# A change to a kernel

A Trainium2 kernel in Tile for eight cores. Each change is traced through the code before it is run; then its result is given, and at the end why.

## The inputs

From the reference program:

~~~python
D_MODEL = 1024
BATCH = 1
SEQ = 512
DEPTH = 2
GRID_W = 64
CTX_LEN = 256
D_MIX = D_MODEL
HEAD_DIM = 64
D_ATT = D_MIX // 4
D_RWKV = D_MIX // 4
D_POOL = D_MIX // 4
D_FOUR = D_MIX - D_ATT - D_RWKV - D_POOL
N_Q_HEADS = D_ATT // HEAD_DIM
N_KV_HEADS = 2
D_KV = N_KV_HEADS * HEAD_DIM
N_RWKV_HEADS = D_RWKV // HEAD_DIM
POOL_WINDOWS = (2, 4, 8, 16)
N_POOL_GROUPS = 4
POOL_GROUP = D_POOL // N_POOL_GROUPS
N_FOUR_GROUPS = 4
FOUR_GROUP = D_FOUR // N_FOUR_GROUPS
DECAY_RANK = 32
ICL_RANK = 32
GATE_RANK = 64
D_FF = 2816
Q_BLOCK = 128
ROPE_THETA = 10000.0
LN_EPS = 1e-5
QK_EPS = 1e-6
GN_EPS = 64e-5
N_SUB = 3
DEEPNORM_ALPHA = (2 * DEPTH) ** 0.25
DEEPNORM_BETA = (8 * DEPTH) ** -0.25
SPLIT_SIZES = (D_ATT, D_KV, D_KV, D_RWKV, D_RWKV, D_RWKV, D_RWKV, D_POOL, D_FOUR)
D_IN = D_ATT + 2 * D_KV + 4 * D_RWKV + D_POOL + D_FOUR
kernel_name = "hybrid_headgroup_dit_block"
F32 = jnp.float32
~~~

The reference program's inputs, by name, type and shape, before any split over the cores:

~~~text
x: bfloat16 [1, 512, 1024]
c: bfloat16 [1, 1024]
ctx: bfloat16 [1, 256, 1024]
c_ctx: bfloat16 [1024]
w_mod: bfloat16 [2, 1024, 9216]
b_mod: bfloat16 [2, 9216]
ln_g: bfloat16 [2, 3, 1024]
ln_b: bfloat16 [2, 3, 1024]
w_ffn_in: bfloat16 [2, 2, 1024, 5632]
w_ffn_out: bfloat16 [2, 2, 2816, 1024]
w_in: bfloat16 [2, 1024, 2048]
q_norm_g: bfloat16 [2, 64]
k_norm_g: bfloat16 [2, 64]
rwkv_mu: bfloat16 [2, 6, 256]
decay_w0: bfloat16 [2, 2, 256]
decay_w1: bfloat16 [2, 2, 256, 32]
decay_w2: bfloat16 [2, 2, 32, 256]
icl_a0: bfloat16 [2, 2, 256]
icl_a1: bfloat16 [2, 2, 256, 32]
icl_a2: bfloat16 [2, 2, 32, 256]
gate_g1: bfloat16 [2, 256, 64]
gate_g2: bfloat16 [2, 64, 256]
k_k: bfloat16 [2, 256]
k_a: bfloat16 [2, 256]
r_k: bfloat16 [2, 4, 64]
gn_g: bfloat16 [2, 256]
gn_b: bfloat16 [2, 256]
pool_w: bfloat16 [2, 4, 64, 64]
pool_scale: bfloat16 [2, 256]
fourier_w: bfloat16 [2, 256, 256]
w_out: bfloat16 [2, 1024, 1024]
~~~

## The kernel

This version passes the check below. Parts that the changes do not touch are left out, as marked.

~~~python
import math
import numpy as np
import concourse.bass as bass
from concourse import mybir
F32, F16, BF, I32 = mybir.dt.float32, mybir.dt.float16, mybir.dt.bfloat16, mybir.dt.int32
A, O, AX_X = mybir.ActivationFunctionType, mybir.AluOpType, mybir.AxisListType.X
G8 = [list(range(8))]
ALL, HEAD = ("core_a", "core_b", "hbm"), ("core_a", "core_b")
ALPHA = 4.0 ** 0.25
CDEC = -math.exp(-0.5)
YS = 1.0 / 64
PSB = {"F": 2, "D": 2, "Q": 2, "A": 2}
# ... lines 13 to 59 left out
        st, ic = (strict, incl) if d == 0 else (strict.T, incl.T)
# ... lines 61 to 77 left out
def kernel(tc, ins, outs):
    nc = tc.nc
    V, S, T, GP, SP = nc.vector, nc.scalar, nc.tensor, nc.gpsimd, nc.sync
# ... lines 81 to 93 left out
    from contextlib import ExitStack
    es = ExitStack()
    with es:
# ... lines 97 to 102 left out
        def ps(shape, dt=F32, tag="Q"):
            n = 1
            for q in shape[1:]:
                n *= q
            full = pp.tile([128, 512 if dt == F32 else 1024], dt, tag="ps" + tag, name="ps" + tag, bufs=PSB[tag])
            v = full[0:shape[0], 0:n]
            if len(shape) == 3:
                v = v.rearrange("p (a b) -> p a b", a=shape[1])
            elif len(shape) == 4:
                v = v.rearrange("p (a b c) -> p a b c", a=shape[1], b=shape[2])
            return v
# ... lines 114 to 133 left out
        class Arena:
# ... lines 135 to 139 left out
            def t(self, shape, dt, name, at=None):
# ... lines 141 to 150 left out
                nm = f"{name}_{uid[0]}"
# ... lines 152 to 291 left out
        def run(g):
            for _ in g:
                pass
# ... lines 295 to 314 left out
        def rsqrt(y, v, tmp):
# ... lines 316 to 318 left out
            for _ in range(2):
# ... lines 320 to 339 left out
        def post2(r, p, l, j, st, nxt):
# ... lines 341 to 350 left out
            if nxt is not None:
                gg, bb, _ = mods[nxt[0]]
# ... lines 353 to 366 left out
        def ffn_run(jobs, hooks={}, tail=(), fin=None, fill=(), pre={}):
            AA.reset()
            fb = [{"sl": [AA.t([128, 256], F32, "silu") for _ in range(2)], "act": AA.t([128, 3, 256], F16, "act"),
                   "snd": AA.t([128, 8, 8, 32], F16, "snd"), "rcv": AA.t([128, 8, 8, 32], F16, "rcv")} for _ in range(2)]
            def gu(i, m):
                l, j, st, _ = jobs[i]
# ... lines 373 to 382 left out
            def dn(i):
                l, j, st, _ = jobs[i]
                wd, bu, ga = wdn[l, j], fb[i % 2], mods[l][2]
                for k in range(8):
                    if k % 2 == 0:
                        py = ps([128, 2, 8, 32], tag="D")
# ... lines 389 to 397 left out
            def psum_(i):
                l, j, st, _ = jobs[i]
# ... lines 400 to 408 left out
            with tc.manual_schedule(engines=MAN):
                n = len(jobs)
                fills = list(fill)
                def step():
                    for f in list(fills):
                        if next(f, 1) == 1:
                            fills.remove(f)
                for i in range(n):
# ... lines 417 to 426 left out
                    next(d_)
                    if i:
                        p = stats(rs)
                    run(d_)
# ... lines 431 to 435 left out
                for g in fills:
                    run(g)
# ... lines 438 to 536 left out
        def mixer(l, last, nxt):
# ... lines 538 to 550 left out
            KD = {}
            for kind, nc_, tg in (("c", 2, "D"), ("l", 4, "F")):
# ... lines 553 to 559 left out
            kc, kl = KD["c"], KD["l"]
            pj = {}
            tb = {"tanh": None, "pre": None}
            def setup():
                V.memset(kc.zB[H0, :, 0:1], 0.0)
                V.memset(kc.zB[H1, :, 129:130], 0.0)
                V.memset(kl.zB[H0, :, 0:1], 0.0)
                V.memset(kl.zB[H1, :, 257:258], 0.0)
                for o in (kc, kl):
                    V.memset(o.p2p[:, 0:1], 0.0)
                    V.memset(o.p2p[:, 2 * o.N + 1:2 * o.N + 2], 0.0)
            def proj(st):
                hh = hT[st]
                o = kc if st == "c" else kl
# ... lines 574 to 606 left out
                if st == "b":
                    V.tensor_copy(kl.zB[H1, :, 0:1], kl.zB[H0, :, 256:257])
                    V.tensor_copy(kl.zB[H0, :, 257:258], kl.zB[H1, :, 1:2])
# ... lines 610 to 627 left out
            def projt(st):
                hh = hT[st]
                i0 = {"a": 0, "b": 2, "c": 4}[st]
                qk, vpf = at["qk"], at["vpf"]
                for i in (i0, i0 + 1):
                    p = ps([128, 320], tag="A")
                    for k in range(8):
                        T.matmul(p, hh[:, k, 128 * (i % 2):128 * (i % 2) + 128], W_[:, k, 0:320], start=k == 0, stop=k == 7)
                    V.tensor_copy(qk[:, i, :], p[:, 0:128])
                    S.copy(vpf[:, i, :], p[:, 128:320])
                    yield
            def qkprep(st):
                i0 = {"a": 0, "b": 2, "c": 4}[st]
                r = slice(2 * i0, 2 * i0 + 4)
                qk = at["qk"][:].rearrange("p i (q c) -> p (i q) c", q=2)[:, r]
                t1, t2, ss = at["qt1"][:, r], at["qt2"][:, r], at["ss"]
                GP.tensor_tensor(t2, qk, qk, O.mult)
                yield
                V.tensor_reduce(ss[:, 0, r], t2, AX_X, O.add)
                yield
                GP.tensor_tensor(t1, qk, d["gc"][:].rearrange("p i q c -> p (i q) c")[:, r], O.mult)
                sw = lambda a, e: a.rearrange("p a (i e) -> p a i e", e=2)[:, :, :, e]
                gs12 = d["gs"][:].rearrange("p i q c -> p (i q) c")[:, r]
                for e in range(2):
                    GP.tensor_tensor(sw(t2, e), sw(qk, 1 - e), sw(gs12, e), O.mult)
                GP.tensor_tensor(t1, t1, t2, O.add)
                ex(S.activation(ss[:, 1, r], ss[:, 0, r], A.Ln, scale=1.0 / 64, bias=eps_t[:, 1:2]))
                ex(S.activation(ss[:, 1, r], ss[:, 1, r], A.Exp, scale=-0.5))
                yield
                V.tensor_tensor(at["qk16"][:, r], t1, bc(ss[:, 1, r], 2, 64), O.mult)
                yield
                p = ps([128, 256], F16, tag="A")
                for i in range(2):
                    g_(T.transpose(p[0:64, 128 * i:128 * i + 128], at["qk16"][:, 2 * (i0 + i) + 1, :], eye[:]))
                yield
                S.copy(at["kT"][:, 128 * i0:128 * i0 + 256], p[0:64, :])
                yield
# ... lines 665 to 720 left out
            def gatebonus(o):
                kn, N = o.kind, o.N
                sendC = at["sendC"]
                if kn == "c" and last:
                    V.memset(sendC[0:64, :, :, 64:96], 0.0)
                    return
                r_, v_ = o.rkv[:, 0, :], o.rkv[:, 2, :]
                sg_ = RA.t([128, 2 * N], F16, "sg" + kn, RA.pos["s2" + kn])
                V.tensor_scalar(sg_[64:128, :], o.th[64:128, :], 0.5, 0.5, O.mult, O.add)
                p = ps([128, 2 * N], tag="Q")
                g_(T.matmul(p[0:64], d["w2"][64:128, :], sg_[64:128, :], start=True, stop=True))
                yield
                if kn == "l":
                    S.mul(sgt(sendC[0:64, :, 1, 0:64]), gst(p[0:64]), 0.5)
                else:
                    S.mul(sendC[0:64, :, 1, 64:96], st8(p[0:64]), 0.5)
                yield
                pr = RA.t([128, N], F16, "prod" + kn)
                V.tensor_tensor(pr[:], r_, o.kd[:], O.mult)
                p = ps([128, N], tag="Q")
                for hf in range(2):
                    g_(T.matmul(p[hrow(hf), :], d["rkb"][hrow(hf), :], pr[hrow(hf), :], start=True, stop=True))
                yield
                for hf in range(2):
                    if kn == "l":
                        V.tensor_tensor(sendC[0:64, :, 0, 32 * hf:32 * hf + 32], st8(p[hrow(hf), :]), st8(v_[hrow(hf), :]), O.mult)
                    else:
                        V.tensor_tensor(sendC[0:64, 4 * hf:4 * hf + 4, 0, 64:96], st4(p[hrow(hf), :]), st4(v_[hrow(hf), :]), O.mult)
                yield
            def gram(o):
# ... lines 751 to 787 left out
                o.TB = [[RA.t([128, 2, 2, 64], F16, f"TB{q}" + kn) for q in range(nq)] for _ in range(2)]
# ... lines 789 to 811 left out
            def gram2(o):
                n, tg, kn, cn = o.n, o.tg, o.kind, o.cn
                gt = "Q" if kn == "l" else "D"
# ... lines 815 to 858 left out
            def merges(o):
                n, tg, kn = o.n, o.tg, o.kind
                nq = n // 2
                o.TTf = RA.t([64, 2, n, 64], F16, "TTf" + kn)
                Yb = [RA.t([128, 2, 64], F16, f"Y{q}" + kn) for q in range(nq)]
                for lv in range(1, 6):
                    pys = []
                    for q in range(nq):
                        tb = o.TB[(lv - 1) % 2][q]
                        py = ps([128, 2, 64], tag=tg)
                        for c in range(2):
                            for hf in range(2):
                                rows = hrow(hf)
                                T.matmul(py[rows, c, :], o.LM[lv][rows, 2 * q + c, :], tb[rows, 0, c, :], start=True, stop=True)
                        pys.append(py)
                    yield
                    for q in range(nq):
                        S.copy(Yb[q][:], pys[q])
                    yield
                    pts = []
                    for q in range(nq):
                        tb, Y = o.TB[(lv - 1) % 2][q], Yb[q]
                        pt = ps([128, 2, 2, 64], tag=tg)
                        for w in ((1,) if lv == 5 else (0, 1)):
                            for c in range(2):
                                for hf in range(2):
                                    rows = hrow(hf)
                                    if w:
                                        T.matmul(pt[rows, 1, c, :], Y[rows, c, :], tb[rows, 1, c, :], start=True, stop=True)
                                    else:
                                        T.matmul(pt[rows, 0, c, :], tb[rows, 1, c, :], Y[rows, c, :], start=True, stop=True)
                        pts.append(pt)
                    yield
                    for q in range(nq):
                        tb, pt = o.TB[(lv - 1) % 2][q], pts[q]
                        if lv < 5:
                            V.tensor_tensor(o.TB[lv % 2][q][:], pt, tb[:], O.add)
                        else:
                            for hf in range(2):
                                V.tensor_tensor(o.TTf[:, hf, 2 * q:2 * q + 2, :], pt[hrow(hf), 1], tb[hrow(hf), 1], O.add)
                    yield
# ... lines 900 to 905 left out
            def trans(o):
                n, tg, kn = o.n, o.tg, o.kind
                TTff = o.TTf[:].rearrange("p h c k -> p (h c) k")
                m = 2 * n
                UVa, UVb = o.UVa, o.UVb
                W1a, W1b = RA.t([64, m, 64], F16, "W1a" + kn, RA.pos["AR" + kn]), RA.t([64, m, 64], F16, "W1b" + kn, RA.pos["AR" + kn] + 128 * m)
                for b in range(m // 4):
                    p = ps([128, 4, 2, 64], tag=tg)
                    sl = slice(4 * b, 4 * b + 4)
                    for q in range(4):
                        T.matmul(p[0:64, q], TTff[:, 4 * b + q, :], o.AXf[:, 4 * b + q, :], start=True, stop=True)
                    S.activation(W1a[:, sl, :], p[0:64, :, 0, :], A.Copy, scale=d0[0:64])
                    V.tensor_scalar(UVa[0:64, sl, :], p[0:64, :, 1, :], d0[0:64], None, O.mult)
                    S.activation(W1b[:, sl, :], p[0:64, :, 0, :], A.Copy, scale=d1[0:64])
                    V.tensor_scalar(UVb[0:64, sl, :], p[0:64, :, 1, :], d1[0:64], None, O.mult)
                    yield
                o.MT = MT = RA.t([64, m, 64], F32, "MT" + kn, RA.pos["zA" + kn])
                o.NN = NN = RA.t([64, m, 64], F32, "NN" + kn, RA.pos["q1" + kn])
                o.W1 = W1 = RA.t([64, m, 64], F16, "W1" + kn, RA.pos["Fc" + kn])
                for b in range(m // 4):
                    pm, pn = ps([128, 4, 64], tag="D"), ps([128, 4, 64], tag=tg)
                    for q in range(4):
                        fa = 4 * b + q
                        fb = m - 1 - fa
                        T.matmul(pm[0:64, q, :], W1a[:, fa, :], o.BKtf[0:64, fa, :], start=True, stop=False)
                        T.matmul(pm[0:64, q, :], W1b[:, fb, :], o.BKtf[0:64, fb, :], start=False, stop=True)
                    for q in range(4):
                        fa = 4 * b + q
                        fb = m - 1 - fa
                        T.matmul(pn[0:64, q, :], o.BKtf[:, fa, :], UVa[:, fa, :], start=True, stop=False)
                        T.matmul(pn[0:64, q, :], o.BKtf[:, fb, :], UVb[:, fb, :], start=False, stop=True)
                    V.tensor_tensor(MT[:, 4 * b:4 * b + 4, :], pm[0:64], o.Dg[:, 4 * b:4 * b + 4, :], O.add)
                    S.copy(NN[:, 4 * b:4 * b + 4, :], pn[0:64])
                    yield
                GP.tensor_tensor(W1[:], W1a[:], W1b[:], O.add)
                GP.tensor_tensor(o.UVf[0:64], UVa[0:64], UVb[0:64], O.add)
                o.Hs = RA.t([64, m, 64], F32, "Hs" + kn, RA.pos["lw" + kn])
                o.Hs16 = RA.t([64, m, 64], F16, "Hs16" + kn, RA.pos["fk" + kn])
            def readq(o):
                n, kn = o.n, o.kind
                m = 2 * n
                o.Qa, o.Qb = RA.t([64, m, 64], F16, "Qa" + kn, RA.pos["hid" + kn]), RA.t([64, m, 64], F16, "Qb" + kn, RA.pos["Yq" + kn])
                for hf in range(2):
                    p = ps([128, n, 64], tag="Q")
                    for c in range(n):
                        f = n * hf + c
                        T.matmul(p[0:64, c, :], o.W1[:, f, :], o.GM[0:64, f, 64:128], start=True, stop=False)
                        T.matmul(p[0:64, c, :], eye[:, hrow(hf)], o.R0[:, c, :], start=False, stop=True)
                    yield
                    sl = slice(n * hf, n * hf + n)
                    S.activation(o.Qa[:, sl, :], p[0:64], A.Copy, scale=d0[0:64])
                    S.activation(o.Qb[:, sl, :], p[0:64], A.Copy, scale=d1[0:64])
                    yield
                o.pr = []
                for b in range(m // 4):
                    p = ps([128, 256], tag=o.tg)
                    for i in range(4):
                        f = 4 * b + i
                        T.matmul(p[0:64, 64 * i:64 * i + 64], o.UVf[:, f, :], o.GM[:, f, 64:128], start=i == 0, stop=False)
                    o.pr.append(p)
                    yield
# ... lines 967 to 971 left out
            def chain(o, rd):
                m = 2 * o.n
                tg = "D" if o.kind == "l" else o.tg
                for st in range(m - 1):
                    dst = o.Hs[:, st + 1, :]
                    if st == 0 and o.kind == "c":
                        V.memset(o.Hs[:, 0, :], 0.0)
                        V.tensor_copy(dst, o.NN[:, 0, :])
                    else:
                        p = ps([128, 64], tag=tg)
                        T.matmul(p[0:64, :], o.MT[:, st, :], o.Hs[:, st, :], start=True, stop=True)
                        yield
                        V.tensor_tensor(dst, p[0:64, :], o.NN[:, st, :], O.add)
                    if rd:
                        S.copy(o.Hs16[:, st, :], o.Hs[:, st, :])
                    yield
                    if rd and st and st >= rd:
                        for x in range(0 if st == rd else st - 1, st):
                            readst(o, x)
            def readout(o, s0):
                n, m, sendB = o.n, 2 * o.n, at["sendB"]
                if o.kind == "c" and last:
                    V.memset(sendB[:, :, 64:96], 0.0)
                    return
                if s0 == m - 1 or s0 == 0:
                    S.copy(o.Hs16[:, s0:m, :], o.Hs[:, s0:m, :])
                else:
                    S.copy(o.Hs16[:, m - 1:m, :], o.Hs[:, m - 1:m, :])
                for x in range(s0, m):
                    readst(o, x)
                for b in range(m // 4):
                    off = 64 if o.kind == "c" else 32 * b
                    (S.copy if b == 0 else V.tensor_copy)(sendB[0:64, :, off:off + 32], st8(o.pr[b][0:64, :]))
            def fourpool(kind):
                sendA, sendB, vpf = at["sendA"], at["sendB"], at["vpf"]
                i0, n, W = (0, 4, 512) if kind == "l" else (4, 2, 256)
                if kind == "c" and last:
                    V.memset(sendA[:, :, 64:96], 0.0)
                    V.memset(at["sendC"][64:128, :, 0, 64:96], 0.0)
                    return
                for w in range(2):
                    tb = ((dftl, dftc), (bandl, bandc))[w][kind == "c"]
                    co = (128, 64)[w]
                    fu = AA.t([64, W], F16, f"fu{w}" + kind)
                    p = ps([128, W], tag="Q")
                    for i in range(n):
                        g_(T.matmul(p[0:64, :], vpf[:, i0 + i, co:co + 64], tb[:, i, :], start=i == 0, stop=i == n - 1))
                    yield
                    S.copy(fu[:], p[0:64, :])
                    yield
                    p = ps([128, W], tag="Q")
                    g_(T.matmul(p[64:128, :], (dfth, d["pw"])[w][:], fu[:], start=True, stop=True))
                    yield
                    dst = (at["sendC"][:, :, 0, :], sendA)[w]
                    ov, iv = (sgt(dst[64:128, :, 0:64]), gst(p[64:128, :])) if kind == "l" else (dst[64:128, :, 64:96], st8(p[64:128, :]))
                    if w:
                        S.activation(ov, iv, A.Copy, scale=sc[64:128, 11:12])
                    else:
                        S.copy(ov, iv)
                    yield
            def att_alloc():
                at["qT"] = AA.t([64, 384], F16, "qT")
                at["atb"] = {nm: [AA.t(sh, dt, nm) for _ in range(2)] for nm, sh, dt in (("mx", [128, 2], F32), ("nm", [128, 1], F32), ("ssum", [128, 2], F32), ("pe", [128, 768], F16), ("rs", [128, 1], F32), ("pT", [128, 6, 128], F16))}
            def attend(j):
# ... lines 1036 to 1073 left out
                    T.transpose(p[:, i, :], pe[:, 128 * i:128 * i + 128], eye[:])
                yield
                V.tensor_copy(pT[:, i0:6, :], p[:, i0:6, :])
                yield
                po_ = ps([128, 128], tag="Q")
                for i in range(i0, 6):
                    T.matmul(po_[0:64, :], vpf[:, i, 0:64], pT[:, i, :], start=i == i0, stop=i == 5)
                yield
                ov = st4(po_[0:64, :])
                if j < 2:
                    S.activation(sendA[0:64, 4 * j:4 * j + 4, 0:32], ov, A.Copy, scale=d0[0:64])
                    S.activation(sendA[0:64, 4 * j:4 * j + 4, 32:64], ov, A.Copy, scale=d1[0:64])
                else:
                    S.activation(sendA[0:64, 0:4, 64:96], ov, A.Copy, scale=d0[0:64])
                    S.activation(sendA[0:64, 4:8, 64:96], ov, A.Copy, scale=d1[0:64])
                yield
            def weave(main, fills, lead=0):
                fills = list(fills)
                def step():
                    while fills:
                        try:
                            next(fills[0])
                            return
                        except StopIteration:
                            fills.pop(0)
                for _ in range(lead):
                    step()
                for _ in main:
                    step()
                return fills
            def seq(*gens):
                for g in gens:
                    yield from g
            def call(f, *a):
                f(*a)
                return
                yield
            fk = {}
            def ex(x):
                if tb["pre"] is not None:
                    after(x, tb["pre"])
                return x
            def th_(x):
                if tb["tanh"] is not None:
                    after(x, tb["tanh"])
                return x
            def begin():
                setup()
                run(proj("c"))
            def mid1():
                fk["c"] = feat(kc)
                projt_alloc()
                next(fk["c"])
                run(projt("c"))
            def lanes(main, gens, w=1):
                gens = list(gens)
                for _ in main:
                    for _ in range(w):
                        for g in list(gens):
                            if next(g, 1) == 1:
                                gens.remove(g)
                return gens
            def expset():
                S.preload_act_table_set("natural_log_exp_and_others")
            def mid2():
                run(seq(proj("a"), projt("a")))
                run(fk["c"])
                expset()
                fk["kc"] = seq(gram(kc), gram2(kc), merges(kc), trans(kc), chain(kc, 0), *([] if last else [readq(kc)]), call(readout, kc, 0))
                next(fk["kc"])
                pb = proj("b")
                next(pb)
                next(pb)
                next(fk["kc"])
                tb["tanh"] = S.preload_act_table_set("silu_and_others")
                run(pb)
            def rest():
                gate[0] = tb["mm"]
                run(feat(kl))
                tb["pre"] = S.preload_act_table_set("natural_log_exp_and_others")
# ... lines 1154 to 1180 stand in the diff
                    incs = [cc.remote_dma_broadcast_einops(x, y, remote_sem=cc.sems[i], rearrange="R p S f -> S p R f") for i, (x, y) in enumerate(pairs)]
                    for i, (x, y) in enumerate(pairs):
                        cc.wait_inc(cc.sems[i], incs[i], acquire=[x])
                if not last:
                    run(modulation(1, 0, 3, PA[:, 117:126]))
                post()
                gate[0] = None
            def sendc():
                a2a(at["rcC"][:].rearrange("p s a t -> p s (a t)"), at["sendC"][:].rearrange("p s a t -> p s (a t)"))
            def senda():
                a2a(at["rcA"][:], at["sendA"][:])
            def sendb():
                a2a(at["rcB"][:], at["sendB"][:])
            def post():
                sendA, sendB, sendC, rcA, rcB, rcC = [at[x] for x in ("sendA", "sendB", "sendC", "rcA", "rcB", "rcC")]
                AA.off = at["at0"]
                wa, wr, wF, w4 = wout[l]
                fA = AA.t([128, 4, 96], F16, "fA")
                pa = lambda t: t.rearrange("p (h e) t -> p h e t", e=2)
                bg = AA.t([128, 2, 2, 96], F32, "bg")
                y = AA.t([128, 2, 96], F16, "ysum")
                fF = AA.t([128, 4, 96], F16, "fF")
                fF2 = AA.t([128, 2, 96], F16, "fF2")
                ysq = AA.t([128, 192], BF, "ysq")
                gv = AA.t([128, 2, 192], F32, "gv")
                yn = AA.t([128, 2, 96], F32, "yn")
                fB = AA.t([128, 2, 96], F16, "fB")
                sts = ("a", "b") if last else GR
                TK = {"a": (0, 32), "b": (32, 64), "c": (64, 96)}
                W3 = 64 if last else 96
                r3 = AA.t([128, 8, W3], F32, "r3")
                t3 = AA.t([128, 8, W3], F32, "t3")
                rs3 = AA.t([128, 8, 2, W3], BF, "rs3")
                n3 = AA.t([128, 8, W3], F32, "n3")
                sm3 = AA.t([128, 4, W3], F32, "sm3")
                hs = {st: AA.t([128, 8, 32], F16, "h3" + st) for st in sts}
                with tc.manual_schedule(engines=MAN):
                    V.tensor_tensor(fF[64:128], pa(rcC[64:128, :, 0, :])[:, :, 0, :], pa(rcC[64:128, :, 0, :])[:, :, 1, :], O.add)
                    pc = rcC[0:64].rearrange("p (m h e) a t -> p m h e (a t)", m=2, h=2)
                    for h in range(2):
                        V.tensor_tensor(bg[hrow(h)].rearrange("p m a t -> p m (a t)"), pc[:, :, h, 0, :], pc[:, :, h, 1, :], O.add)
                    V.tensor_tensor(bg[:, :, 0, :], bg[:, :, 0, :], bc(PB[:, 22 + 2 * l:24 + 2 * l], 2, 96), O.add)
                    pF = ps([128, 2, 96])
                    for n in range(2):
                        for h in range(4):
                            T.matmul(pF[:, n, :], w4[64:128, h, 128 * n:128 * n + 128], fF[64:128, h, :], start=h == 0, stop=h == 3)
                    S.copy(fF2[:], pF)
                    po2 = [ps([128, 4, 96], tag="F") for _ in range(2)]
                    def outp(ph):
                        for m in range(8):
                            ms = slice(128 * m, 128 * m + 128)
                            ops = ([(wa[:, h, ms], fA[:, h, :]) for h in range(4)], [(wF[:, h, ms], fF2[:, h, :]) for h in range(2)], [(wr[:, h, ms], fB[:, h, :]) for h in range(2)])[ph]
                            for i, (w_, x_) in enumerate(ops):
                                T.matmul(po2[m // 4][:, m % 4, :], w_, x_, start=ph == 1 and i == 0 and m % 4 == 0, stop=ph == 2 and i == 1 and m % 4 == 3)
                    outp(1)
                    py_ = rcB[:].rearrange("p (m h e) t -> p m h e t", m=2, h=2)
                    for h in range(2):
                        V.tensor_tensor(y[hrow(h)], py_[0:64, :, h, 0, :], py_[0:64, :, h, 1, :], O.add)
                    f2 = lambda t: t.rearrange("p h t -> p (h t)")
                    S.activation(ysq[:], f2(y[:]), A.Square)
                    pm = ps([128, 192], tag="D")
                    pe2 = ps([128, 192], tag="D")
                    T.matmul(pm, onesg[:], f2(y[:]), start=True, stop=True)
                    T.matmul(pe2, onesgb[:], ysq[:], start=True, stop=True)
                    S.activation(gv[:, 0], pm, A.Square)
                    V.tensor_tensor(f2(yn[:]), f2(y[:]), pm, O.subtract)
                    V.tensor_tensor(gv[:, 1], pe2, gv[:, 0], O.subtract)
                    V.tensor_scalar(gv[:, 1], gv[:, 1], 0.0, None, O.max)
                    S.activation(gv[:, 0], gv[:, 1], A.Ln, bias=eps_t[:, 2:3])
                    S.activation(gv[:, 0], gv[:, 0], A.Exp, scale=-0.5)
                    V.tensor_tensor(fA[:], pa(rcA[:])[:, :, 0, :], pa(rcA[:])[:, :, 1, :], O.add)
                    V.tensor_tensor(yn[:], yn[:], bc(PB[:, 18 + 2 * l:20 + 2 * l], 2, 96), O.mult)
                    V.tensor_tensor(f2(yn[:]), f2(yn[:]), gv[:, 0], O.mult)
                    V.tensor_tensor(yn[:], yn[:], bg[:, :, 0, :], O.add)
                    V.tensor_tensor(fB[:], yn[:], bg[:, :, 1, :], O.mult)
                    outp(0)
                    outp(2)
                    ga = mods[l][2]
                    for mh in range(2):
                        ks = slice(4 * mh, 4 * mh + 4)
                        V.tensor_tensor(t3[:, ks, 0:64], po2[mh][:, :, 0:64], bc(ga[:, 0, 1, ks], 2, 64), O.mult)
                        if not last:
# ... lines 1263 to 1280 left out
                    gg, bb, _ = mods[nxt[0]]
                    for s_, t0, t1 in (((1, 64, 96),) if not last else ()) + ((0, 0, 64),):
# ... lines 1283 to 1302 left out
                    if not last:
# ... lines 1304 to 1325 left out
        with tc.manual_schedule(engines=MAN):
# ... lines 1327 to 1336 left out
            run(modulation(0, 0, 1, bmT[:]))
# ... lines 1338 to 1347 left out
            for st in GR:
                gg, bb, _ = mods[0]
# ... lines 1350 to 1401 left out
        def startfill():
# ... lines 1403 to 1408 left out
            run(modulation(0, 1, 3, PA[:, 111:117]))
# ... lines 1410 to 1441 left out
~~~

## The check

Each version is built for the chip and then run in the instruction-level simulator with its race detector on. The run must end, and the outputs must be finite and agree with the reference within bounds. A version can fail by a data race, a semaphore race, a deadlock, NaN or inf, wrong values, a read of memory that it has not written, or a refusal by the build. The simulator fills memory that was never written with NaN and refuses most reads of bytes that still belong to an earlier tile. Tile gives a tile its slot at its first write; tiles of one tag take their slots in the order in which the code first writes them, while other ready work may be reordered; a deadlock over slots is found when the kernel is built.

## Change 1, to the kernel above

~~~diff
--- before.py
+++ after.py
@@ -1154,27 +1154,28 @@
                 after(tb["pre"], kl.lasttanh)
                 run(gram(kl))
                 run(fk["kc"])
+                att_alloc()
+                def tail_():
+                    yield from merges(kl)
+                    yield from trans(kl)
+                    p = ps([128, 64], tag="D")
+                    T.matmul(p[0:64, :], kc.MT[:, 3, :], kc.Hs[:, 3, :], start=True, stop=True)
+                    V.tensor_tensor(kl.Hs[:, 0, :], p[0:64, :], kc.NN[:, 3, :], O.add)
+                    yield
+                    rq = readq(kl)
+                    next(rq)
+                    for _ in chain(kl, 4):
+                        next(rq, None)
+                        yield
+                    run(rq)
+                    readout(kl, 6)
                 run(gram2(kl))
-                run(merges(kl))
-                run(trans(kl))
-                p = ps([128, 64], tag="D")
-                T.matmul(p[0:64, :], kc.MT[:, 3, :], kc.Hs[:, 3, :], start=True, stop=True)
-                V.tensor_tensor(kl.Hs[:, 0, :], p[0:64, :], kc.NN[:, 3, :], O.add)
-                run(readq(kl))
-                run(chain(kl, 4))
-                readout(kl, 6)
                 run(projt("b"))
-                for st in ("c", "a", "b"):
-                    run(qkprep(st))
-                run(fourpool("c"))
-                run(gatebonus(kc))
-                run(fourpool("l"))
-                run(gatebonus(kl))
-                att_alloc()
-                if not last:
-                    run(attend(2))
-                run(attend(0))
-                run(attend(1))
+                att = seq(qkprep("c"), qkprep("a"), qkprep("b"), *([] if last else [attend(2)]))
+                oth = seq(fourpool("c"), gatebonus(kc), fourpool("l"), gatebonus(kl))
+                left = lanes(tail_(), [seq(att, attend(0), attend(1)), oth])
+                for g in left:
+                    run(g)
                 fl_ = lambda t: t.rearrange("p s a t -> p s (a t)")
                 pairs = [(fl_(at["rcC"][:]), fl_(at["sendC"][:])), (at["rcB"][:], at["sendB"][:]), (at["rcA"][:], at["sendA"][:])]
                 with tc.collective(replica_groups=G8, shared_outs=[x for x, _ in pairs], sems=3) as cc:
~~~

### Trace

1. Hunk by hunk. `att_alloc()` moves ahead of `gram2(kl)` (AA arena). New `tail_` holds `merges(kl)`, `trans(kl)`, the `Hs[:, 0, :]` seed (tag D), `readq(kl)` interleaved with `chain(kl, 4)`, and `readout(kl, 6)`. `projt("b")` (tag A) moves ahead of that work. `att` is the `qkprep`s plus `attend(2)` when not last. `oth` is `fourpool` and `gatebonus` for both kinds. `lanes` advances both once per yield of `tail_`, and leftovers run to the end. Tags A, D, F and Q have two slots each.

2. Trip counts. `merges(kl)` has five levels of four yields, 20. `trans(kl)` has m = 8, so `m // 4` = 2 and two loops give 4. The seed adds 1. `chain` has 7 trips of two yields, 14. `tail_` therefore yields 39 times. `qkprep` shows six yields, so three of them take at least 18 trips. `oth` takes 8 + 4 or 5 + 8 + 4 or 5, about 26 trips when not last, and fewer when last, because the c parts return without yielding.

3. Does `readst` run before `o.pr`, `o.Qa` and `o.Qb` exist? `readq` yields 2 + 2 for its halves and 1 + 1 for `o.pr`, six in all. One `next(rq)` precedes the chain, then one comes per chain yield. The first `readst` comes when `chain` resumes after st = 4, its tenth yield; `rq` has been advanced 11 times, so `readq` is exhausted. At st = 4 x runs over 0 to 3, at st = 5 x is 4, at st = 6 x is 5, and `readout(kl, 6)` does 6 and 7. Each step is read once.

4. `Hs16` contents: `S.copy(o.Hs16[:, st, :], ...)` covers 0 to 6 and `readout` copies 7, since s0 = 6 is neither 7 nor 0. Every element is written before its `readst`. `chain` reads `Hs[:, 0, :]`, written by the seed add after `trans` has created `kl.Hs`; the Python order is sound because `yield from trans(kl)` finishes first.

5. Do F slots run out? `merges` writes two `pys`, then two `pts` after the copies into `Yb`. That is the old order for a single stream. `trans` takes F for `p` and `pn`, each read in the same step. `readq` then holds both F slots as `o.pr` until `readout`. During that span `chain` takes `tg = "D" if o.kind == "l"`, and `fourpool`, `gatebonus` and the printed part of `attend` take Q. `qkprep` takes A. Nothing printed asks for a third F. The tag of the score tiles of `attend` is left out.

6. Q pressure. `fourpool` holds one Q across a yield, `gatebonus` one, `readq` one, `attend` one in `po_`. Could a third Q block TensorE for ever? In the writing trip the blocked matmul needs a reader on ScalarE or VectorE. Each generator writes in one step and reads in its next, so the pending reader depends on matmuls issued before the blocked one.

7. The tightest case: `rq` writes its second Q in a trip after `V.tensor_tensor(dst, p[0:64, :], ...)` and `S.copy(o.Hs16...)`. In the next trip `chain` issues a matmul, then `rq` issues `S.activation(o.Qa...)`. That activation waits only on the Q matmul, and on no later TensorE instruction. If the attention lane's matmul is blocked in between, the activation still runs and frees the slot. `oth` is almost drained by trip 26, where `readq` starts. No cycle appears.

8. D: the seed `p` is read in its own step; the chain `p` is live over one yield. One D is held by the tail at most outside `trans`, where `pm` is read in the same step. A: `qkprep` holds one at a time, and `projt("b")` is finished before `lanes` starts.

9. Accumulation bits. `fourpool` issues its whole `start=i == 0 ... stop=i == n - 1` group without a yield. `o.pr` starts with `start=i == 0` and stays open while other lanes run matmuls. The Trainium skill's page on PSUM says a starting matmul clears the bits of its own 2 KiB bank on the quadrants it writes, and no other bank. Each `ps` tile is a full bank of 512 fp32, so the other lanes cannot clear the bits of `o.pr`. The same full-bank tiles keep different tiles' engine accesses out of one bank.

10. Sources of the lanes. `fourpool` and `attend` read `vpf`; `projt("c")`, `projt("a")` and now `projt("b")` all precede `lanes`. `qkprep` slices are disjoint: r is 8:12, 0:4, 4:8. `attend` needs `kT` and `qk16`, and `att` finishes all three `qkprep`s first. `qT` and `atb` exist before use. When not last, `attend(2)` precedes `attend(0)`, and `left` drains before `pairs` sends.

11. Shared send buffers. `fourpool` writes rows 64:128 of `sendC` and `sendA`; `gatebonus` writes rows 0:64 of `sendC`; `attend` writes rows 0:64 of `sendA`; `readout` alone writes `sendB` in these lanes for kl. The regions do not meet.

12. Activation tables. `tb["pre"]` loads `natural_log_exp_and_others` before this region, and no preload for another set stands among the lanes. Interleaved Ln, Exp and Copy therefore need no switch of anchor.

13. Arena overlays. `gatebonus` writes `sg` at `RA.pos["s2" + kn]`, formerly after all of the tail. For kc the tail still reads `kc.MT`, `kc.NN` and `kc.Hs`, placed at "zA", "q1" and "lw". For kl, `trans` places tiles at "AR", "zA", "q1", "Fc", "lw" and "fk", and `readq` at "hid" and "Yq". None of these names is "s2". Whether a 1024-byte or 2048-byte tile such as `NN` runs on into "s2" depends on left-out sizes; the printed lines show no overlap.

14. `Hs16` at "fk" is now first written while `readq` still reads `W1`, `GM`, `R0` and `UVf`. `W1` sits at "Fc"; the places of the others are left out. `Hs` itself is claimed by its slice 0 before `readq`, as before. `gatebonus(kl)` reads `rkv`, `th` and `kd`, which formerly had to survive until after the tail, so an earlier read of them is easier to satisfy. `pr` is a fresh RA allocation and `fu` a fresh AA allocation; the set of allocations is unchanged and only their order moved, so the arena totals stay the same.

15. Weighing. The gravest candidates were a premature `readst`, closed by 11 advances against six, and a slot cycle, closed on printed lines by the write-then-read steps and by `chain` taking D. The riskiest new access is the early write of `sg` at "s2" together with `Hs16` at "fk"; the differing position names speak for safety, with sizes unseen. The score tags of `attend` are the other unseen point. The forecast is a pass.

Verdict before the run: it passes the check (chance of passing: 75 in 100).

### Result

The version passed the check.

## Why change 1 passed

A near version read memory that it had not written, or went out of bounds:

~~~text
concourse.bass_interp.WorkerFailure: Worker process crashed during simulation: 1 (exit code 1), 2 (exit code 1), 3 (exit code 1), 4 (exit code 1), 5 (exit code 1), 6 (exit code 1), 7 (exit code 1), 8 (exit code 1)
Worker 1 raised RuntimeError: Attempt to read data for sbuf tensor vpf_233_3511 (id: 383) accessed memory that's potentially conflicting with
- silu_221_2540 (line 152, id: 328)
(The other workers' errors are in this exception's `r
~~~

From that version to this one:

~~~diff
--- before.py
+++ after.py
@@ -1171,5 +1171,6 @@
                     readout(kl, 6)
                 run(gram2(kl))
-                att = seq(projt("b"), qkprep("c"), qkprep("a"), qkprep("b"), *([] if last else [attend(2)]))
+                run(projt("b"))
+                att = seq(qkprep("c"), qkprep("a"), qkprep("b"), *([] if last else [attend(2)]))
                 oth = seq(fourpool("c"), gatebonus(kc), fourpool("l"), gatebonus(kl))
                 left = lanes(tail_(), [seq(att, attend(0), attend(1)), oth])
~~~

The easiest place to break was the read of `vpf` by `fourpool("l")`. It has `i0, n = 0, 4`, so its matmuls read `vpf[:, 0]` to `vpf[:, 3]`; `projt("b")` writes entries 2 and 3, one per yield. `run(projt("b"))` issues both writes before `lanes` starts, and Tile orders the later reads behind them.

The near version put `projt("b")` first in the `att` lane. With `last` true, `fourpool("c")` and `gatebonus(kc)` return without yielding, so the first step of `oth` already reaches `fourpool("l")`. At that point `projt("b")` has been advanced once, and only entry 2 is written. The read of entry 3 meets bytes of the arena that an earlier tile still owns. The message names `vpf` as the tile read and a `silu` tile, made in `ffn_run`, as the conflicting owner. It does not name the reading instruction, so entry 3 in the last mixer is the likely pair. With `last` false, `fourpool("c")` and `gatebonus(kc)` yield 8 + 4 times first, so entries 2 and 3 are written well before `fourpool("l")`.

The deciding rule, that a write must be issued before the read that needs it, comes from the code's generator order and the checker's message.

The trace in hindsight. The forecast was right. Step 10 decided it: `projt("b")` is complete before `lanes`. Step 15 ranked other places as riskiest and did not list this one. Step 2 is false in "8 + 4 or 5 + 8 + 4 or 5, about 26": `gatebonus` has four yields, so `oth` has 8 + 4 + 8 + 4 = 24, and 12 when last. The overlap argument in step 7 used 26; `oth` in fact ends in trip 25, before `readq` starts in trip 26. Step 11 is false for the last mixer in "`fourpool` writes rows 64:128 of `sendC` and `sendA`": with `last` true, `fourpool("c")` runs `V.memset(sendA[:, :, 64:96], 0.0)`, which covers all rows. The regions still do not meet, because `attend(2)` is then skipped and `attend(0)` and `attend(1)` write only columns 0 to 63. Steps 5, 13, 14 and 15 leaned on left-out tags, positions and sizes; the pass settles for the simulator that they caused no failure, and shows nothing about the chip.

To carry over. When generators are interleaved, check each producer and consumer in different lanes with the early-return arms taken, since a `return` before the first `yield` moves the next reader into the first trip.
